# A change to a kernel

A Trainium2 kernel in raw Bass. Each change is traced through the code before it is run; then its result is given, and at the end why.

## The inputs

From the reference program:

~~~python
D_MODEL = 1024
BATCH = 1
SEQ = 512
DEPTH = 2
N_EVEN = (DEPTH + 1) // 2
N_ODD = DEPTH // 2
M_WIDTH = D_MODEL // 2
M_HEADS = 4
M_HEAD_DIM = M_WIDTH // M_HEADS
M_CONV = 4
QKV_BLOCK = 4
M_CHUNK = 64
S_WIDTH = D_MODEL // 2
S_GROUP = 16
S_GROUPS = S_WIDTH // S_GROUP
S_STATE = 64
DT_MIN = 1e-3
DT_MAX = 1e-1
IN_EVEN = 2 * M_WIDTH + S_WIDTH
MIX_EVEN = M_WIDTH + S_WIDTH
H_EXPAND = 128
H_HEADS = D_MODEL // H_EXPAND
H_WIDTH = H_HEADS * H_EXPAND
H_CHUNK = 64
IN_ODD = 4 * H_WIDTH
D_FF = -(-8 * D_MODEL // (3 * 256)) * 256
EPS = 1e-6
GRID_W = 64
CHUNK = 128
Q_BLOCK = 128
N_HEADS = 8
N_KV_HEADS = 2
HEAD_DIM = 64
GQA_GROUP = N_HEADS // N_KV_HEADS
ATTN_WIDTH = N_HEADS * HEAD_DIM
KV_WIDTH = N_KV_HEADS * HEAD_DIM
SG_HEADS = 8
SG_HEAD_DIM = 64
SG_WIDTH = SG_HEADS * SG_HEAD_DIM
MIX_WIDTH = ATTN_WIDTH + SG_WIDTH
IN_WIDTH = ATTN_WIDTH + 2 * KV_WIDTH + 2 * SG_WIDTH
D_FF_2 = 2816
CONV_W = 3
ROPE_THETA = 10000.0
_drawn_inputs = setup_inputs
def setup_inputs(seed=0):
    out = dict(first_inputs(seed))
    for name, value in second_inputs(seed + 1).items():
        if name != "x":
            out[name + "_2"] = value
    return out
def setup_inputs(seed=0):
    import zlib
    import numpy as np
    out = dict(_drawn_inputs(seed))
    spreads = {}
    factors = {'ab_conv_b': 3.871,
     'ab_a_re': 8.0,
     'ab_b_glu': 8.0,
     'c_lb_raw': 7.497,
     'q_norm_g_2': 7.096,
     'k_norm_g_2': 7.112,
     'sg_norm_g_2': 6.507,
     'sg_b_2': 3.343,
     'conv_b_2': 5.971}
    for name, (base, spread) in spreads.items():
        noise = np.random.default_rng([zlib.crc32(name.encode()), seed]).standard_normal(out[name].shape)
        drawn = base * np.exp(spread * noise) if base else spread * noise
        out[name] = __import__('jax').numpy.asarray(drawn.astype(out[name].dtype))
    for name, factor in factors.items():
        out[name] = (out[name] * factor).astype(out[name].dtype)
    return out
~~~

## The kernel

This version passes the check below. Parts that the changes do not touch are left out, as marked.

~~~python
from contextlib import ExitStack, contextmanager
import numpy as np
import concourse.bass as bass
from concourse import mybir
F32 = mybir.dt.float32
F32R = mybir.dt.float32r
ALU = mybir.AluOpType
ACT = mybir.ActivationFunctionType
AX = mybir.AxisListType
P = 128
SEQ = 512
D = 1024
KD = D // P
TT = SEQ // P
D_FF = 2816
KF = D_FF // P
EPS = 1e-6
RING = 4
AHEAD = 3
SLAB_K = 8
# ... lines 21 to 27 left out
HEAD = 64
# ... lines 29 to 37 left out
    at = 0
# ... lines 39 to 48 left out
def constants():
# ... lines 50 to 63 left out
    inv = (1.0 / (np.float32(10000.0) ** (np.arange(0, 32, 2, dtype=np.float32) / np.float32(32)))).astype(np.float32)
# ... lines 65 to 76 left out
class Count:
    def __init__(self):
        self.seen, self.shift = {}, {}
    def __call__(self, sem, by=1):
        self.seen[sem.name] = self.seen.get(sem.name, 0) + by
        return self.now(sem)
    def now(self, sem):
        value = self.seen.get(sem.name, 0)
        return value if sem.name not in self.shift else self.shift[sem.name] + value
    @contextmanager
    def loop(self, eng, times, per):
        before = dict(self.seen)
        with eng.Fori(0, times) as i:
            self.shift = {sem.name: i * by for sem, by in per}
# ... lines 91 to 93 left out
        want = {sem.name: by for sem, by in per}
# ... lines 95 to 97 left out
def program(nc, a, upto):
    ctx = ExitStack()
    with ctx:
        top = [-(-nc.sbuf_base // 64) * 64]
        def place(name, shape, dt=F32, at=None):
            size = 4 * int(np.prod(shape[1:]))
            if at is None:
                at = top[0]
                top[0] += -(-size // 32) * 32
                assert top[0] <= nc.sbuf_usable_end, (name, top[0])
            return nc.alloc_sbuf_tensor_at(name, list(shape), dt, offset=at)
        def sem(name):
            return ctx.enter_context(nc.semaphore(name))
        w_raw = place("w_raw", [P, RING, SLAB_K, P])
        w_hi = place("w_hi", [P, RING, SLAB_K, P], F32R)
        w_lo = place("w_lo", [P, RING, SLAB_K, P], F32R)
        x = place("x", [P, KD, SEQ])
        H0 = top[0]
        h_hi = place("h_hi", [P, KD, SEQ], F32R)
        h_lo = place("h_lo", [P, KD, SEQ], F32R)
        M0 = top[0]
        hid_hi = place("hid_hi", [P, KF, SEQ], F32R)
        hid_lo = place("hid_lo", [P, KF, SEQ], F32R)
        M1 = top[0]
        par = place("par", [P, ROW_BLOCKS * P])
        lead = place("lead", [P, 3 * P])
        shifted, ident, ones = lead[:, 0:2 * P], lead[:, P:2 * P], lead[:, 2 * P:3 * P]
        early = place("early", [P, 32 + 4 * P + 2 * P + SEQ + P + 1])
        quad = early[:, 0:32]
        pick = early[0:M_HEADS, 32:32 + 4 * P].rearrange("k (h m) -> k h m", h=M_HEADS)
        causal = early[:, 544:672]
        causal_c = early[:, 672:800]
        restart = early[:, 800:1312]
# ... lines 131 to 138 stand in the diff
        lstm_wif = place("lstm_wif", [P, 12, 8])
        lstm_bif = place("lstm_bif", [M_HEADS, 2])
        lb = place("lb", [P, 8, 8])
        def m(name, shape, kb, dt=F32):
            assert M0 + 1024 * kb + 4 * int(np.prod(shape[1:])) <= M1, name
            return place(name, shape, dt, at=M0 + int(1024 * kb))
        def hm(name, shape, kb):
            assert H0 + 1024 * kb + 4 * int(np.prod(shape[1:])) <= M0, name
            return place(name, shape, F32, at=H0 + int(1024 * kb))
# ... lines 148 to 150 left out
        sq_ab = m("sq_ab", [P, KD, SEQ], 0)
        sq_in = m("sq_in", [P, KD, SEQ], 64)
        y_mix = m("y_mix", [P, KD, SEQ], 64)
        sq_mix = m("sq_mix", [P, KD, SEQ], 0)
        y_ffn = hm("y_ffn", [P, KD, SEQ], 0)
        sq_ffn = hm("sq_ffn", [P, KD, SEQ], 16)
# ... lines 157 to 230 left out
        bank = [ctx.enter_context(nc.psum_tensor(f"bank{b}", [P, 512], F32)) for b in range(8)]
        us_dram = nc.dram_tensor("us_dram", [4 * P, STEP, CH], F32, kind="Internal").ap()
        ys_dram = nc.dram_tensor("ys_dram", [4 * P, STEP, CH], F32, kind="Internal").ap()
        bank_free = [sem(f"bank{b}_free") for b in range(8)]
        raw_full = [sem(f"raw{s}_full") for s in range(RING)]
        hi_done = sem("hi_done")
        lo_done = sem("lo_done")
        slab_done = sem("slab_done")
        lead_in, x_in, early_in, rows_in = sem("lead_in"), sem("x_in"), sem("early_in"), sem("rows_in")
        s5_in_sem, lstm_in = sem("s5_in"), sem("lstm_in")
# ... lines 241 to 247 stand in the diff
        scalar_step = sem("scalar_step")
        def five(name):
            return {k: sem(f"{name}_{k}") for k in ("pe_to_vector", "pe_to_scalar", "vector_to_pe",
                                                     "scalar_to_pe", "vector_to_scalar", "scalar_to_vector")}
        prep, s5, lstm, hgrn, att = five("prep"), five("s5"), five("lstm"), five("hgrn"), five("att")
        us_stored, us_loaded, ys_stored, ys_loaded = (sem(k) for k in ("us_stored", "us_loaded", "ys_stored", "ys_loaded"))
        late_in, us_ready, ys_ready = sem("late_in"), sem("us_ready"), sem("ys_ready")
        out_turned, out_ready, out_stored = sem("out_turned"), sem("out_ready"), sem("out_stored")
# ... lines 256 to 259 left out
        parts = [["ab_in", "ab_glu", "ab_out"], ["ffn1", "ffn2"], ["c_in", "c_out"], ["ffn1", "ffn2"],
                 ["s_in", "s_out"], ["up", "down"], ["s_in", "s_out"], ["up", "down"]][:upto]
# ... lines 262 to 264 left out
        N_SLABS = sum(SIZE[s] for part in parts for s in part)
        def col(name, i=0):
            c = ROWS[name] + i
            return par[:, c:c + 1]
        def col_at(name, i):
            return par[:, bass.ds(i + ROWS[name], 1)]
        block = ctx.enter_context(nc.Block())
        @block.sync
        def _(sp):
# ... lines 274 to 276 left out
            slab = [0]
            def load(src):
                s = slab[0] % RING
                if slab[0] >= RING:
                    sp.wait_ge(lo_done, n(lo_done))
                sp.dma_start(w_raw[:, s, 0:src.shape[1]], src).then_inc(raw_full[s], 16)
# ... lines 283 to 341 left out
        def _(pool):
            n = Count()
            def load_rows(src, first):
                at = 0
                while at < src.shape[0]:
                    r = (first + at) % P
                    k = min(P - r, src.shape[0] - at)
                    pool.dma_start(rows[r:r + k, (first + at) // P, 0:src.shape[1]] if src.shape[1] == P else None,
                                   src[at:at + k]).then_inc(rows_in, 16)
                    row_dmas[0] += 1
                    at += k
            def twice(src, first):
                r, b = first % P, first // P
                for h in range(2):
                    pool.dma_start(rows[r:r + src.shape[0], b, HEAD * h:HEAD * h + HEAD], src).then_inc(rows_in, 16)
# ... lines 357 to 368 left out
            for i in range(2):
                first = ROWS["up_conv"] + i * 4 * 2 * KF
                load_rows(a["conv_w_2"][i].rearrange("t (k p) -> (t k) p", p=P), first)
                load_rows(a["conv_b_2"][i].rearrange("(k p) -> k p", p=P), first + 3 * 2 * KF)
# ... lines 373 to 375 left out
            for v, (first, second) in enumerate(((b_re, b_im), (b_im, b_re))):
                pool.dma_start(s5_b[0:STATE, v], first).then_inc(s5_in_sem, 16)
                pool.dma_start(s5_b[STATE:P, v], second).then_inc(s5_in_sem, 16)
            for v, (first, second) in enumerate(((c_re, c_im), (c_im, c_re))):
# ... lines 380 to 383 left out
            for v, key in enumerate(("ab_wq", "ab_wk", "ab_wv")):
                pool.dma_start(lstm_w4[:, v], a[key][0].rearrange("n d e -> (n d) e").rearrange("(t p) e -> p t e", p=P))\
                    .then_inc(lstm_in, 16)
            pool.dma_start(lstm_wif[:], a["ab_w_if"][0].rearrange("(k p) g -> p k g", p=P)).then_inc(lstm_in, 16)
# ... lines 388 to 393 stand in the diff
            by_step = us_dram.rearrange("(g p) i c -> i p g c", p=GW)
            for i in range(STEP):
                k = STEP - 1 - i
                pool.dma_start(u_step[GW * k:GW * k + GW], by_step[i]).then_inc(us_loaded, 16)
            pool.wait_ge(ys_ready, 1)
            by_step = ys_dram.rearrange("(g p) j c -> j p g c", p=GW)
            for j in range(STEP):
# ... lines 401 to 409 stand in the diff
                for h in range(8):
                    pool.dma_start(sgb[HEAD * (h % 2):HEAD * (h % 2) + HEAD, h // 2],
# ... lines 412 to 417 stand in the diff
            at = {"slab": 0, "bank": 0}
            def take(b):
                pe.wait_ge(bank_free[b], n(bank_free[b]))
                return bank[b]
            def product(hi, lo, slabs, tiles):
                for _ in range(tiles):
                    out = take(at["bank"] % RING)
                    kt = 0
                    for many in slabs:
                        s = at["slab"] % RING
                        pe.wait_ge(lo_done, n(lo_done))
                        for k in range(many):
                            for w, v in ((w_hi, hi), (w_lo, hi), (w_hi, lo)):
                                mm = nc.tensor.matmul(out[:], w[:, s, k], v[:, kt],
                                                      start=(kt == 0 and w is w_hi and v is hi),
                                                      stop=(kt == sum(slabs) - 1 and v is lo))
                            kt += 1
                        mm.then_inc(slab_done, 1)
                        at["slab"] += 1
                    at["bank"] += 1
            def products(hi, lo, slabs, tiles):
                times = tiles // RING
                per = [(lo_done, RING * len(slabs))] + [(bank_free[b], 1) for b in range(RING)]
                if times == 1:
                    product(hi, lo, slabs, RING)
                    return
                with n.loop(pe, times, per):
# ... lines 445 to 456 stand in the diff
                out = take(k % RING)
                for t in range(TT):
                    mm = nc.tensor.transpose(out[:, t * P:(t + 1) * P], x_tok[:, t, k * P:(k + 1) * P], ident)
                mm.then_inc(x_turned, 1)
            pe.wait_ge(rows_in, 16 * row_dmas[0])
            for b in range(ROW_BLOCKS):
                out = take(4 + b % 4)
                r = block_rows(b)
                nc.tensor.transpose(out[:, 0:r], rows[0:r, b], ident[0:r, 0:r]).then_inc(par_turned, 1)
            def s5_prepare():
                pe.wait_ge(s5_in_sem, 16 * 9)
                for v in range(2):
                    out = take(5 + v)
                    for b in range(4):
                        mm = nc.tensor.transpose(out[:, b * P:(b + 1) * P], s5_crow[:, v, b], ident)
                    mm.then_inc(prep["pe_to_vector"], 1)
                pe.wait_ge(prep["vector_to_pe"], n(prep["vector_to_pe"]))
                for i in range(GROUPS // 4):
                    out = take(4 + i % 4)
                    for g in range(4):
                        mm = nc.tensor.transpose(out[:, g * P:(g + 1) * P],
                                                 s5_q[:, 4 * i + g].rearrange("p k w -> p (k w)"), ident)
                    mm.then_inc(prep["pe_to_scalar"], 1)
                pe.wait_ge(prep["vector_to_pe"], n(prep["vector_to_pe"]))
                out = take(4)
# ... lines 482 to 519 left out
            def lstm_run():
# ... lines 521 to 539 left out
                out = take(6)
                for t in range(TT):
                    mm = nc.tensor.transpose(out[:, 4 * t:4 * t + 4], rowv[:, 7, t * P:(t + 1) * P], ident[0:4, 0:4])
                mm.then_inc(lstm["pe_to_vector"], 1)
                pe.wait_ge(lstm["scalar_to_pe"], n(lstm["scalar_to_pe"]))
                for h in range(M_HEADS):
                    for v, row in ((0, 3), (1, 5)):
                        out = take(4 + v)
                        nc.tensor.matmul(out[:], pick[:, h], rowv[:, row], start=True, stop=True)\
                            .then_inc(lstm["pe_to_scalar"], 1)
                    for t in range(TT):
                        out = take(6 + t % 2)
                        nc.tensor.matmul(out[:, 0:SEQ - t * P], km[:, h, t * P:(t + 1) * P], qm[:, h, t * P:SEQ],
                                         start=True, stop=True).then_inc(lstm["pe_to_vector"], 1)
                    num, den = take(0), take(1)
                    for t in range(TT):
                        pe.wait_ge(lstm["vector_to_pe"], n(lstm["vector_to_pe"]))
                        nc.tensor.matmul(num[:, t * P:SEQ], vt[:, h, t], sc_m[:, t, t * P:SEQ], start=(t == 0), stop=(t == 3))
                        mm = nc.tensor.matmul(den[:, t * P:SEQ], ones, sc_m[:, t, t * P:SEQ], start=(t == 0), stop=(t == 3))
                    mm.then_inc(lstm["pe_to_vector"], 1)
                    out = take(2)
                    pe.wait_ge(lstm["vector_to_pe"], n(lstm["vector_to_pe"]))
                    nc.tensor.matmul(out[:], ones, lstm_t[:, 2], start=True, stop=True).then_inc(lstm["pe_to_vector"], 1)
                    out = take(3)
                    pe.wait_ge(lstm["scalar_to_pe"], n(lstm["scalar_to_pe"]))
                    nc.tensor.matmul(out[:], ones, lstm_t[:, 0], start=True, stop=True).then_inc(lstm["pe_to_scalar"], 1)
# ... lines 566 to 573 stand in the diff
                lstm_run()
                pe.wait_ge(h_ready, n(h_ready, 8))
                products(h_hi, h_lo, [8], 8)
# ... lines 577 to 591 stand in the diff
                    pe.wait_ge(hgrn["scalar_to_pe"], n(hgrn["scalar_to_pe"]))
                    for t in range(TT):
                        mm = nc.tensor.transpose(out[:, t * P:(t + 1) * P], c_i[:, t * P:(t + 1) * P], ident)
                    mm.then_inc(hgrn["pe_to_scalar"], 1)
                    out = take(5)
                    pe.wait_ge(hgrn["vector_to_pe"], n(hgrn["vector_to_pe"]))
                    for t in range(TT):
                        mm = nc.tensor.transpose(out[:, t * P:(t + 1) * P], c_k[:, t * P:(t + 1) * P], ident)
                    mm.then_inc(hgrn["pe_to_scalar"], 1)
                    out = take(6)
# ... lines 602 to 605 left out
                    u = take(0), take(1)
# ... lines 607 to 612 left out
                    out = take(2)
# ... lines 614 to 621 left out
                    out = take(3)
                    pe.wait_ge(hgrn["scalar_to_pe"], n(hgrn["scalar_to_pe"]))
                    nc.tensor.matmul(out[:], ones, c_o[:], start=True, stop=True).then_inc(hgrn["pe_to_scalar"], 1)
                pe.wait_ge(h_ready, n(h_ready, C_HEADS))
# ... lines 626 to 634 stand in the diff
                    for h in range(4):
                        mm = nc.tensor.transpose(out[:, h * P:(h + 1) * P], sgw[:, 4 * v + h], ident)
                    mm.then_inc(att["pe_to_scalar"], 1)
                pe.wait_ge(att["scalar_to_pe"], n(att["scalar_to_pe"]))
                out = take(6)
                for t in range(TT):
                    mm = nc.tensor.transpose(out[:, t * P:(t + 1) * P], va[:, t * P:(t + 1) * P], ident)
                mm.then_inc(att["pe_to_scalar"], 1)
                for t in range(TT):
                    out = take((7, 4, 5, 6)[t])
                    for f in range(4):
                        mm = nc.tensor.transpose(out[:, f * P:(f + 1) * P], vva[:, f, t * P:(t + 1) * P], ident)
                    mm.then_inc(att["pe_to_scalar"], 1)
                for t in range(5):
                    out = take(4 + 2 * (t % 2))
                    pe.wait_ge(att["scalar_to_pe"], n(att["scalar_to_pe"]))
                    nc.tensor.matmul(out[:], halves, g_t[:, t % 2], start=True, stop=True).then_inc(att["pe_to_scalar"], 1)
                    out = take(5 + 2 * (t % 2))
# ... lines 653 to 655 left out
                out = take(6)
                nc.tensor.matmul(out[:], swap, qa[:, 4], start=True, stop=True).then_inc(att["pe_to_vector"], 1)
                for j in range(4):
                    out = take(j)
# ... lines 660 to 667 left out
                def scores(u):
# ... lines 669 to 671 left out
                    out = take(4 + u % 2)
# ... lines 673 to 675 left out
                for u in range(8 * TT):
# ... lines 677 to 679 left out
                    out = take(6 + u % 2)
                    pe.wait_ge(att["vector_to_pe"], n(att["vector_to_pe"]))
                    for s in range(TT):
                        mm = nc.tensor.transpose(out[:, s * P:(s + 1) * P], prob[:, u % 2, s * P:(s + 1) * P], ident)
                    mm.then_inc(att["pe_to_scalar"], 1)
                    if t == TT - 1:
                        if h % 2 == 0:
                            o = take(h // 2)
# ... lines 688 to 692 left out
                        mm.then_inc(att["pe_to_scalar"], 1)
                for v in range(2):
                    sums(g_t, 4)
                pe.wait_ge(h_ready, n(h_ready, KD))
# ... lines 697 to 704 stand in the diff
                         lambda: gated(1), lambda: conv_ffn(1)][:upto]:
                part()
            pe.wait_ge(x_ready, KD * (1 + upto))
            for t in range(TT):
                for v in range(2):
                    out = take(4 + (2 * t + v) % 4)
                    for k in range(4):
                        mm = nc.tensor.transpose(out[:, k * P:(k + 1) * P], x[:, 4 * v + k, t * P:(t + 1) * P], ident)
                    mm.then_inc(out_turned, 1)
        @block.scalar
        def _(act):
            n = Count()
            at = {"split": 0, "bank": 0}
            def split():
                if at["split"] < N_SLABS:
                    s = at["split"] % RING
                    act.wait_ge(raw_full[s], n(raw_full[s], 16))
                    nc.scalar.activation(w_hi[:, s], w_raw[:, s], ACT.Copy).then_inc(hi_done, 1)
                    at["split"] += 1
            def slab():
                act.wait_ge(slab_done, n(slab_done))
                split()
            def turns(times, slabs, body, extra=()):
                dry = at["split"] + times * slabs > N_SLABS
                k = times - dry
                if k > 1:
                    per = [(slab_done, slabs)] + [(raw_full[s], 16 * slabs // RING) for s in range(RING)] + list(extra)
                    with n.loop(act, k, per) as i:
                        body(i)
                    at["split"] += (k - 1) * slabs
                elif k:
                    body(0)
                if dry:
                    body(times - 1)
            def turned_bank():
                at["bank"] += 1
                return (at["bank"] - 1) % RING
            def squares(src, dst, wait=None):
                for k in range(src.shape[1]):
# ... lines 744 to 755 stand in the diff
                            slab()
                        b = (first + t) % RING
                        k = bass.ds(i * RING + t, 1)
                        nc.scalar.activation(sq[:, k], bank[b][:].unsqueeze(1), ACT.Square).then_inc(sq_ready, 1)
                        nc.scalar.activation(y[:, k], bank[b][:].unsqueeze(1), ACT.Copy).then_inc(bank_free[b], 1)
                turns(2, RING * slabs, body)
                at["bank"] += KD
                deviation(D)
            def s5_prepare():
# ... lines 765 to 769 left out
                nc.scalar.activation(s5_r8[:], v[1], ACT.Exp, scale=float(STEP))
# ... lines 771 to 801 left out
            def lstm_run():
# ... lines 803 to 805 left out
                for k in range(4):
                    for v, (dst, scale) in enumerate(((qm, 1.0), (km, float(P) ** -0.5), (vf, 1.0), (vt, 1.0))):
                        act.wait_ge(lstm["pe_to_scalar"], n(lstm["pe_to_scalar"]))
                        to = dst[:, k] if v < 3 else dst[:, k].rearrange("p t w -> p (t w)")
                        nc.scalar.activation(to, bank[4 + v][:], ACT.Copy, scale=scale).then_inc(bank_free[4 + v], 1)
# ... lines 811 to 814 left out
                nc.scalar.activation(r[2], bank[5][0:M_HEADS, :], ACT.Abs, bias=f_b).then_inc(scalar_step, 1)
                nc.scalar.activation(r[1], bank[5][0:M_HEADS, :], ACT.Identity, bias=f_b).then_inc(bank_free[5], 1)
                nc.scalar.activation(r[0], bank[4][0:M_HEADS, :], ACT.Identity, bias=i_b).then_inc(bank_free[4], 1)
                act.wait_ge(scalar_step, n(scalar_step))
                nc.scalar.activation(r[3], r[2], ACT.Exp, scale=-1.0).then_inc(scalar_step, 1)
                act.wait_ge(scalar_step, n(scalar_step))
                nc.scalar.activation(r[4], r[3], ACT.Ln, bias=1.0).then_inc(lstm["scalar_to_vector"], 1)
                act.wait_ge(lstm["vector_to_scalar"], n(lstm["vector_to_scalar"]))
                nc.scalar.activation(r[5], r[4], ACT.Exp, scale=-1.0).then_inc(lstm["scalar_to_pe"], 1)
                for h in range(M_HEADS):
# ... lines 825 to 832 left out
                    nc.scalar.activation(lstm_t[:, 0], lstm_t[:, 3], ACT.Square).then_inc(lstm["scalar_to_pe"], 1)
# ... lines 834 to 855 left out
            def ffn(i):
# ... lines 857 to 859 left out
                def body(i):
# ... lines 861 to 867 left out
            def c():
# ... lines 869 to 874 left out
                for dst, func in ((qc, ACT.Silu), (fc, ACT.Sigmoid), (ic, ACT.Copy), (gc, ACT.Silu)):
                    def body(i):
                        for t in range(RING):
                            slab()
                            b = (first + t) % RING
                            nc.scalar.activation(dst[:, bass.ds(i * RING + t, 1)], bank[b][:].unsqueeze(1), func)\
                                .then_inc(bank_free[b], 1)
                    turns(2, RING, body)
                    at["bank"] += 8
                with n.loop(act, C_HEADS, [(hgrn["vector_to_scalar"], 2), (hgrn["pe_to_scalar"], 4)]) as h:
                    nc.scalar.activation(c_i[:].unsqueeze(1), ic[:, bass.ds(h, 1)], ACT.Copy).then_inc(hgrn["scalar_to_pe"], 1)
# ... lines 886 to 890 left out
                    nc.scalar.activation(tmp[:, 1], c_d[:], ACT.Exp, scale=-1.0).then_inc(hgrn["scalar_to_vector"], 1)
# ... lines 892 to 896 left out
                    act.wait_ge(hgrn["pe_to_scalar"], n(hgrn["pe_to_scalar"]))
                    nc.scalar.activation(c_o[:], bank[2][:], ACT.Square).then_inc(hgrn["scalar_to_pe"], 1)
                    act.wait_ge(hgrn["pe_to_scalar"], n(hgrn["pe_to_scalar"]))
                    nc.scalar.activation(tmp[:, 2], bank[3][:], ACT.Sqrt, bias=eps[:, 0:1], scale=1.0 / P)\
# ... lines 901 to 907 stand in the diff
                    b = turned_bank()
                    dst = qa[:, t] if t < 5 else va[:] if t == 5 else ua[:, t - 6] if t < 10 else vva[:, t - 10]
                    nc.scalar.activation(dst, bank[b][:], ACT.Copy if t < 6 else ACT.Gelu_apprx_tanh).then_inc(bank_free[b], 1)
                act.drain().then_inc(att["scalar_to_pe"], 1)
# ... lines 912 to 922 left out
                for t in range(5):
                    nc.scalar.activation(g_t[:, t % 2], qa[:, t], ACT.Square).then_inc(att["scalar_to_pe"], 1)
                    act.wait_ge(att["pe_to_scalar"], n(att["pe_to_scalar"]))
                    nc.scalar.activation(g_t[:, 2 + t % 2], bank[4 + 2 * (t % 2)][:], ACT.Sqrt, bias=eps[:, 0:1], scale=1.0 / HEAD)\
                        .then_inc(att["scalar_to_vector"], 1)
                act.wait_ge(att["vector_to_scalar"], n(att["vector_to_scalar"]))
                nc.scalar.activation(g_small[:, 0:32], g_small[:, 0:32], ACT.Sqrt, bias=eps[:, 0:1], scale=1.0 / HEAD)\
                    .then_inc(att["scalar_to_vector"], 1)
                def exps(u):
                    act.wait_ge(att["vector_to_scalar"], n(att["vector_to_scalar"]))
                    nc.scalar.activation(prob[:, u % 2], bank[4 + u % 2][:], ACT.Exp, bias=g_small[:, 34 + u % 2:35 + u % 2],
                                         scale=HEAD ** -0.5, accum_out=g_small[:, 36 + u % 2:37 + u % 2])\
# ... lines 935 to 948 left out
                act.drain().then_inc(scalar_step, 1)
                act.wait_ge(scalar_step, n(scalar_step))
                squares(oa, g_t)
                deviation(4 * P)
# ... lines 953 to 967 stand in the diff
                def body(j):
                    for p in range(2):
                        for v in range(2):
                            slab()
                            k = j * 2 + (p + v * KF + base)
                            nc.scalar.activation(tmp[:, 2 * p + v], bank[(first + 2 * p + v) % RING][:], ACT.Identity,
                                                 scale=col_at("up_conv", k + 2 * KF), bias=col_at("up_conv", k + 6 * KF))\
                                .then_inc(act_for_dve, 1)
                        act.wait_ge(dve_for_act, n(dve_for_act))
# ... lines 977 to 983 stand in the diff
            act.wait_ge(par_ready, 1)
            act.wait_ge(lstm_in, 16 * 6)
            for part in [ab, lambda: ffn(0), c, lambda: ffn(1), lambda: gated(0), lambda: conv_ffn(0),
                         lambda: gated(1), lambda: conv_ffn(1)][:upto]:
                part()
        @block.vector
        def _(dve):
            n = Count()
            at = {"split": 0, "bank": 0}
            def split():
                if at["split"] < N_SLABS:
                    s = at["split"] % RING
                    dve.wait_ge(hi_done, n(hi_done))
                    nc.vector.tensor_tensor(w_lo[:, s], w_raw[:, s], w_hi[:, s].bitcast(F32), ALU.subtract).then_inc(lo_done, 1)
                    at["split"] += 1
            def turns(times, slabs, body, extra=()):
                dry = at["split"] + times * slabs > N_SLABS
                k = times - dry
                if k > 1:
                    with n.loop(dve, k, [(slab_done, slabs), (hi_done, slabs)] + list(extra)) as i:
                        body(i)
                    at["split"] += (k - 1) * slabs
                elif k:
                    body(0)
                if dry:
                    body(times - 1)
            def step(ins):
                ins.then_inc(vector_step, 1)
                n(vector_step)
            def settle(s=vector_step):
                dve.wait_ge(s, n.now(s))
            def own(ins, s):
                ins.then_inc(s, 1)
                n(s)
            def flag(s):
                dve.drain().then_inc(s, 1)
            def tt(out, x0, x1, op):
                step(nc.vector.tensor_tensor(out, x0, x1, op))
            def ts(out, x0, s1, s2, op0, op1):
                if op1 is None:
                    step(nc.vector.tensor_scalar(out, x0, s1, None, op0))
                else:
                    step(nc.vector.tensor_scalar(out, x0, s1, s2, op0, op1))
            def stt(out, x0, sc, x1, op0, op1):
# ... lines 1028 to 1036 stand in the diff
                settle()
                for j, src in enumerate(srcs):
                    own(nc.vector.tensor_tensor(h_lo[:, k0 + j], src, h_hi[:, k0 + j].bitcast(F32), ALU.subtract), h_ready)
# ... lines 1040 to 1059 stand in the diff
                    n(slab_done)
            def leave(slabs):
                def body(i):
                    only_split(RING * slabs)
                turns(2, RING * slabs, body)
                at["bank"] += KD
            def s5_prepare():
# ... lines 1067 to 1069 left out
                for j in range(2):
                    dve.wait_ge(prep["pe_to_vector"], n(prep["pe_to_vector"]))
                    step(nc.vector.tensor_copy(s5_c[:, j], bank[5 + j][:].rearrange("p (g w) -> p g w", g=GROUPS)))
# ... lines 1073 to 1078 left out
                ts(v[3], v[2], 1.0 / TWO_PI, ROUND, ALU.mult, ALU.add)
                settle()
                ts(v[3], v[3], -ROUND, None, ALU.add, None)
                settle()
                stt(v[4], v[3], -PI_HIGH, v[2], ALU.mult, ALU.add)
                settle()
                stt(v[4], v[3], -PI_MID, v[4], ALU.mult, ALU.add)
# ... lines 1086 to 1162 left out
                nc.vector.tensor_tensor(s5_q[:], s5_q[:], s5_big[:], ALU.add).then_inc(prep["vector_to_pe"], 1)
# ... lines 1164 to 1207 left out
            def s5_run():
# ... lines 1209 to 1240 left out
                for t in range(4):
                    split()
                    dve.wait_ge(slab_done, n(slab_done))
# ... lines 1244 to 1250 left out
            def lstm_run():
# ... lines 1252 to 1286 left out
                for h in range(M_HEADS):
# ... lines 1288 to 1290 left out
                    for t in range(TT):
                        nc.vector.tensor_scalar(lstm_t[:, t, t * P:SEQ], e_m[:, 0, t * P:SEQ], g_col[:, t, h:h + 1], 0.0,
                                                ALU.add, ALU.min).then_inc(lstm["vector_to_scalar"], 1)
# ... lines 1294 to 1339 left out
            def ffn(i):
                normal_h(x, ("norm", 32 * i + 16))
                first = at["bank"]
                def body(j):
                    for p in range(2):
                        only_split(2)
                        g, u = (first + 2 * p) % RING, (first + 2 * p + 1) % RING
                        dve.wait_ge(slab_done, n.now(slab_done))
# ... lines 1348 to 1362 left out
            def c():
# ... lines 1364 to 1387 left out
                for j in range(4):
                    def body(i):
# ... lines 1390 to 1444 left out
            def gated(i):
# ... lines 1446 to 1488 left out
                for j in range(4):
                    dve.wait_ge(att["pe_to_vector"], n(att["pe_to_vector"]))
                    tt(tmp[:, j].rearrange("p (c w) -> p c w", c=TT), bank[j][:].rearrange("p (c w) -> p c w", c=TT),
                       sgb[:, j].unsqueeze(1).to_broadcast([P, TT, P]), ALU.add)
# ... lines 1493 to 1496 left out
                def maxima(u):
                    dve.wait_ge(att["pe_to_vector"], n(att["pe_to_vector"]))
                    step(nc.vector.tensor_reduce(g_small[:, 32 + u % 2:33 + u % 2], bank[4 + u % 2][:], AX.X, ALU.max))
# ... lines 1500 to 1503 left out
                for u in range(8 * TT):
# ... lines 1505 to 1508 left out
                    step(nc.vector.reciprocal(g_small[:, 38 + u % 2:39 + u % 2], g_small[:, 36 + u % 2:37 + u % 2]))
# ... lines 1510 to 1514 left out
                normal_h(ua, ("sg_gain", 4 * i), 4)
                add_result(1)
            def add_result(slabs):
                first = at["bank"]
                def body(i):
                    for t in range(RING):
                        only_split(slabs)
                        b = (first + t) % RING
                        dve.wait_ge(slab_done, n.now(slab_done))
                        k = bass.ds(i * RING + t, 1)
                        own(nc.vector.tensor_tensor(x[:, k], x[:, k], bank[b][:].unsqueeze(1), ALU.add), x_ready)
                        flag(bank_free[b])
                turns(2, RING * slabs, body, [(x_ready, RING)])
                at["bank"] += KD
            def conv_ffn(i):
                normal_h(x, ("ffn_norm", 8 * i))
                first = at["bank"]
                base = i * 8 * KF
                def body(j):
                    for p in range(2):
                        only_split(2)
                        for v in range(2):
                            b = (first + 2 * p + v) % RING
                            k = j * 2 + (p + v * KF + base)
                            c_ = tmp[:, 2 * p + v]
                            dve.wait_ge(act_for_dve, n(act_for_dve))
                            stt(c_[:, 1:SEQ], bank[b][:, 0:SEQ - 1], col_at("up_conv", k), c_[:, 1:SEQ], ALU.mult, ALU.add)
                            settle()
                            ins = nc.vector.scalar_tensor_tensor(c_[:, 0:SEQ - 1], bank[b][:, 1:SEQ],
                                                                 col_at("up_conv", k + 4 * KF), c_[:, 0:SEQ - 1], ALU.mult, ALU.add)
                            if v == 0:
                                ins.then_inc(dve_for_act, 1)
                            else:
                                step(ins)
                        settle()
                        dve.wait_ge(act_for_dve, n(act_for_dve))
                        kk = bass.ds(j * 2 + p, 1)
# ... lines 1552 to 1555 left out
                        own(nc.vector.tensor_tensor(hid_lo[:, kk], tmp[:, 2 * p + 1:2 * p + 2], hid_hi[:, kk].bitcast(F32),
# ... lines 1557 to 1563 left out
            nc.vector.memset(eps[:], EPS).then_inc(eps_ready, 1)
            for b in range(8):
                flag(bank_free[b])
            for k in range(KD):
# ... lines 1568 to 1571 left out
                own(dve.drain(), x_ready)
# ... lines 1573 to 1610 left out
~~~

## The check

Each version is built for the chip and then run in the instruction-level simulator with its race detector on. The run must end, and the outputs must be finite and agree with the reference within bounds. A version can fail by a data race, a semaphore race, a deadlock, NaN or inf, wrong values, a read of memory that it has not written, or a refusal by the build. The simulator fills memory that was never written with NaN and refuses most reads of bytes that still belong to an earlier tile.

## Change 1, to the kernel above

~~~diff
--- before.py
+++ after.py
@@ -131,8 +131,10 @@
         swap = early[:, 1312:1440]
         sign = early[:, 1440:1441]
         eps = place("eps", [P, 1])
-        rstd = place("rstd", [P, SEQ])
-        rinv = place("rinv", [P, SEQ])
+        sq_sum = place("sq_sum", [P, SEQ])
+        dev = place("dev", [P, TT])
+        inv = place("inv", [P, TT])
+        warm = place("warm", [P, 1])
         tmp = place("tmp", [P, 4, SEQ])
         small = place("small", [P, 256])
         lstm_w4 = place("lstm_w4", [P, 3, 4, 4])
@@ -241,7 +243,8 @@
         x_turned, x_ready = sem("x_turned"), sem("x_ready")
         par_turned, par_ready = sem("par_turned"), sem("par_ready")
         eps_ready = sem("eps_ready")
-        sq_ready, stat_ready, std_ready = sem("sq_ready"), sem("stat_ready"), sem("std_ready")
+        sq_ready, sum_ready, stat_ready, std_ready = (sem(k) for k in ("sq_ready", "sum_ready", "stat_ready", "std_ready"))
+        inv_ready, scale_ready, pool_step = sem("inv_ready"), sem("scale_ready"), sem("pool_step")
         h_ready, hid_ready, evac_ready = sem("h_ready"), sem("hid_ready"), sem("evac_ready")
         act_for_dve, dve_for_act = sem("ffn_scalar_to_vector"), sem("ffn_vector_to_scalar")
         vector_step = sem("vector_step")
@@ -388,6 +391,16 @@
             for v in range(2):
                 pool.dma_start(lstm_bif[:, v:v + 1], a["ab_b_if"][0, M_HEADS * v:M_HEADS * v + M_HEADS].unsqueeze(1))\
                     .then_inc(lstm_in, 16)
+            def add_squares(sq):
+                n(sq_ready, 1)
+                for k in range(1, KD - 1):
+                    pool.wait_ge(sq_ready, n(sq_ready))
+                    if k > 1:
+                        pool.wait_ge(pool_step, n(pool_step))
+                    nc.gpsimd.tensor_tensor(sq_sum[:], sq[:, 0] if k == 1 else sq_sum[:], sq[:, k], ALU.add)\
+                        .then_inc(pool_step if k < KD - 2 else sum_ready, 1)
+                n(sq_ready, 1)
+            add_squares(sq_ab)
             pool.wait_ge(us_ready, 1)
             pool.dma_start(us_dram.rearrange("(k p) i c -> p k i c", p=P), us[:]).then_inc(us_stored, 16)
             pool.wait_ge(us_stored, 16)
@@ -401,9 +414,15 @@
                 pool.dma_start(by_step[j], ys_step[GW * j:GW * j + GW]).then_inc(ys_stored, 16)
             pool.wait_ge(ys_stored, 16 * STEP)
             pool.dma_start(ys[:], ys_dram.rearrange("(k p) j c -> p k (j c)", p=P)).then_inc(ys_loaded, 16)
+            for part, norms in enumerate(((sq_mix,), (sq_in, sq_ffn), (sq_in, sq_mix), (sq_in, sq_ffn), (sq_in,))):
+                if part < upto:
+                    for sq in norms:
+                        add_squares(sq)
             for i in range(2):
                 if upto <= 4 + 2 * i:
                     break
+                if i:
+                    add_squares(sq_ffn)
                 pool.wait_ge(x_ready, 8 * (5 + 2 * i))
                 pool.dma_start(late[:], a["late"]).then_inc(late_in, 16)
                 pool.dma_start(sgw[:], a["sg_w_2"][i].rearrange("h p q -> p h q")).then_inc(late_in, 16)
@@ -412,6 +431,9 @@
                                    a["sg_b_2"][i, h].partition_broadcast(HEAD)).then_inc(late_in, 16)
                 pool.dma_start(sgn[:], a["sg_norm_g_2"][i].rearrange("h d -> (h d)").partition_broadcast(P))\
                     .then_inc(late_in, 16)
+                n(sq_ready, 8)
+                if upto > 5 + 2 * i:
+                    add_squares(sq_in)
         @block.tensor
         def _(pe):
             n = Count()
@@ -445,12 +467,46 @@
                     product(hi, lo, slabs, RING)
                 at["slab"] += (times - 1) * RING * len(slabs)
                 at["bank"] += (times - 1) * RING
-            def sums(squares, tiles, ready=None):
+            def group(hi, lo):
+                outs = [take((at["bank"] + t) % RING) for t in range(AHEAD)]
+                for k in range(KD):
+                    pe.wait_ge(h_ready, n(h_ready))
+                    for t in range(AHEAD):
+                        s = (at["slab"] + t) % RING
+                        if k == 0:
+                            pe.wait_ge(lo_done, n(lo_done))
+                        for w, v in ((w_hi, hi), (w_lo, hi), (w_hi, lo)):
+                            mm = nc.tensor.matmul(outs[t][:], w[:, s, k], v[:, k], start=(k == 0 and w is w_hi and v is hi),
+                                                  stop=(k == KD - 1 and v is lo))
+                        if k == KD - 1:
+                            mm.then_inc(slab_done, 1)
+                at["slab"] += AHEAD
+                at["bank"] += AHEAD
+            def from_h(tiles):
+                group(h_hi, h_lo)
+                product(h_hi, h_lo, [KD], -(AHEAD - tiles) % RING)
+                if tiles - AHEAD >= RING:
+                    products(h_hi, h_lo, [KD], (tiles - AHEAD) // RING * RING)
+            def sums(squares, tiles):
                 out = take(4)
-                for k in range(tiles):
-                    pe.wait_ge(sq_ready, n(sq_ready))
-                    mm = nc.tensor.matmul(out[:], ones, squares[:, k], start=(k == 0), stop=(k == tiles - 1))
+                if tiles == KD:
+                    pe.wait_ge(sum_ready, n(sum_ready))
+                    n(sq_ready, KD - 1)
+                    terms = [sq_sum[:], squares[:, KD - 1]]
+                else:
+                    terms = [squares[:, k] for k in range(tiles)]
+                pe.wait_ge(sq_ready, n(sq_ready, 1 if tiles == KD else tiles))
+                for t in range(TT):
+                    for k, term in enumerate(terms):
+                        mm = nc.tensor.matmul(out[:, t:t + 1], term[:, t * P:(t + 1) * P], ones[:, 0:1], start=(k == 0),
+                                              stop=(k == len(terms) - 1))
                 mm.then_inc(stat_ready, 1)
+                out = take(5)
+                pe.wait_ge(inv_ready, n(inv_ready))
+                for t in range(TT):
+                    mm = nc.tensor.matmul(out[:, t * P:(t + 1) * P], inv[:, t:t + 1].to_broadcast([P, P]), ident,
+                                          start=True, stop=True)
+                mm.then_inc(scale_ready, 1)
             pe.wait_ge(lead_in, 16)
             pe.wait_ge(x_in, 16)
             for k in range(KD):
@@ -566,8 +622,7 @@
             def ab():
                 s5_prepare()
                 sums(sq_ab, KD)
-                pe.wait_ge(h_ready, n(h_ready, KD))
-                products(h_hi, h_lo, [8], 12)
+                from_h(12)
                 s5_run()
                 pe.wait_ge(h_ready, n(h_ready, 4))
                 product(h_hi, h_lo, [4], 4)
@@ -577,15 +632,13 @@
                 sums(sq_mix, KD)
             def ffn(i):
                 sums(sq_in, KD)
-                pe.wait_ge(h_ready, n(h_ready, KD))
-                products(h_hi, h_lo, [8], 2 * KF)
+                from_h(2 * KF)
                 pe.wait_ge(hid_ready, n(hid_ready, KF))
                 products(hid_hi, hid_lo, DOWN, 8)
                 sums(sq_ffn, KD)
             def c():
                 sums(sq_in, KD)
-                pe.wait_ge(h_ready, n(h_ready, KD))
-                products(h_hi, h_lo, [8], 32)
+                from_h(32)
                 per = [(hgrn["scalar_to_pe"], 3), (hgrn["vector_to_pe"], 3)] + [(bank_free[b], 1) for b in range(7)]
                 with n.loop(pe, C_HEADS, per):
                     out = take(4)
@@ -626,9 +679,8 @@
                 products(h_hi, h_lo, [8], 8)
                 sums(sq_mix, KD)
             def gated(i):
-                sums(sq_in, KD)
-                pe.wait_ge(h_ready, n(h_ready, KD))
-                product(h_hi, h_lo, [8], 14)
+                sums(sq_ffn if i else sq_in, KD)
+                from_h(14)
                 pe.wait_ge(late_in, n(late_in, 16 * 11))
                 for v in range(2):
                     out = take(4 + v)
@@ -697,8 +749,7 @@
                 products(h_hi, h_lo, [8], 8)
             def conv_ffn(i):
                 sums(sq_in, KD)
-                pe.wait_ge(h_ready, n(h_ready, KD))
-                products(h_hi, h_lo, [8], 2 * KF)
+                from_h(2 * KF)
                 pe.wait_ge(hid_ready, n(hid_ready, KF))
                 products(hid_hi, hid_lo, DOWN, 8)
             for part in [ab, lambda: ffn(0), c, lambda: ffn(1), lambda: gated(0), lambda: conv_ffn(0),
@@ -744,12 +795,15 @@
                     if wait is not None:
                         act.wait_ge(wait, n(wait))
                     nc.scalar.activation(dst[:, k], src[:, k], ACT.Square).then_inc(sq_ready, 1)
+            def load_root():
+                nc.scalar.activation(warm[:], eps[:], ACT.Sqrt)
             def deviation(width):
                 act.wait_ge(stat_ready, n(stat_ready))
-                nc.scalar.activation(rstd[:], bank[4][:], ACT.Sqrt, bias=eps[:, 0:1], scale=1.0 / width)\
+                nc.scalar.activation(dev[:], bank[4][:, 0:TT], ACT.Sqrt, bias=eps[:, 0:1], scale=1.0 / width)\
                     .then_inc(std_ready, 1)
             def leave(y, sq, slabs):
                 first = at["bank"]
+                load_root()
                 def body(i):
                     for t in range(RING):
                         for _ in range(slabs):
@@ -901,7 +955,8 @@
                         .then_inc(hgrn["scalar_to_vector"], 1)
                 leave(y_mix, sq_mix, 1)
             def gated(i):
-                squares(x, sq_in, x_ready)
+                if i == 0:
+                    squares(x, sq_in, x_ready)
                 deviation(D)
                 for t in range(14):
                     slab()
@@ -953,15 +1008,23 @@
                 act.wait_ge(att["vector_to_scalar"], n(att["vector_to_scalar"]))
                 squares(ua, g_t)
                 deviation(4 * P)
-                stay(1)
-            def stay(slabs):
+                stay(1, sq_in)
+            def stay(slabs, sq):
+                load_root()
                 def body(i):
-                    for _ in range(RING * slabs):
-                        slab()
-                turns(2, RING * slabs, body)
+                    for t in range(RING):
+                        for _ in range(slabs - 1):
+                            slab()
+                        act.wait_ge(slab_done, n(slab_done))
+                        if sq is not None:
+                            act.wait_ge(x_ready, n(x_ready))
+                        split()
+                        if sq is not None:
+                            k = bass.ds(i * RING + t, 1)
+                            nc.scalar.activation(sq[:, k], x[:, k], ACT.Square).then_inc(sq_ready, 1)
+                turns(2, RING * slabs, body, [(x_ready, RING)] if sq is not None else [])
                 at["bank"] += KD
             def conv_ffn(i):
-                squares(x, sq_in, x_ready)
                 deviation(D)
                 first = at["bank"]
                 base = i * 8 * KF
@@ -977,7 +1040,7 @@
                         nc.scalar.activation(tmp[:, 2 * p], tmp[:, 2 * p], ACT.Silu).then_inc(act_for_dve, 1)
                 turns(KF // 2, RING, body, [(dve_for_act, 2)])
                 at["bank"] += 2 * KF
-                stay(3)
+                stay(3, sq_ffn if i == 0 else None)
             act.wait_ge(eps_ready, 1)
             for _ in range(AHEAD):
                 split()
@@ -1028,9 +1091,9 @@
                 step(nc.vector.scalar_tensor_tensor(out, x0, sc, x1, op0, op1))
             def inverse():
                 dve.wait_ge(std_ready, n(std_ready))
-                step(nc.vector.reciprocal(rinv[:], rstd[:]))
-                settle()
+                nc.vector.reciprocal(inv[:], dev[:]).then_inc(inv_ready, 1)
                 flag(bank_free[4])
+                dve.wait_ge(scale_ready, n(scale_ready))
             def parts_of_h(srcs, k0):
                 for j, src in enumerate(srcs):
                     ts(h_hi[:, k0 + j], src, 1.0, None, ALU.mult, None)
@@ -1040,20 +1103,24 @@
                 settle(h_ready)
             def normal_h(src, gain, k0=0):
                 inverse()
-                for k in range(0, src.shape[1], 4):
-                    for j in range(4):
-                        stt(tmp[:, j], src[:, k + j], col(gain[0], gain[1] + k + j), rinv[:], ALU.mult, ALU.mult)
-                    settle()
-                    parts_of_h([tmp[:, j] for j in range(4)], k0 + k)
+                for k in range(0, src.shape[1], 2):
+                    ts_ = [tmp[:, (k + j) % 4] for j in range(2)]
+                    for j in range(2):
+                        stt(ts_[j], src[:, k + j], col(gain[0], gain[1] + k + j), bank[5][:], ALU.mult, ALU.mult)
+                    settle()
+                    parts_of_h(ts_, k0 + k)
+                flag(bank_free[5])
             def add_normal(y, gain):
                 inverse()
-                for k in range(0, KD, 4):
-                    for j in range(4):
-                        stt(tmp[:, j], y[:, k + j], col("norm", gain + k + j), rinv[:], ALU.mult, ALU.mult)
-                    settle()
-                    for j in range(4):
-                        own(nc.vector.tensor_tensor(x[:, k + j], x[:, k + j], tmp[:, j], ALU.add), x_ready)
-                    settle(x_ready)
+                for k in range(0, KD, 2):
+                    for j in range(2):
+                        stt(tmp[:, (k + j) % 4], y[:, k + j], col("norm", gain + k + j), bank[5][:], ALU.mult, ALU.mult)
+                    settle()
+                    for j in range(2):
+                        own(nc.vector.tensor_tensor(x[:, k + j], x[:, k + j], tmp[:, (k + j) % 4], ALU.add), x_ready)
+                    if k:
+                        settle(x_ready)
+                flag(bank_free[5])
             def only_split(slabs):
                 for _ in range(slabs):
                     split()
~~~

### Trace

1. The hunks in order.
   - Placement: `rstd` and `rinv` go; `sq_sum` [P,512], `dev` and `inv` [P,4] and `warm` [P,1] arrive.
   - Semaphores: `sum_ready`, `inv_ready`, `scale_ready` and `pool_step` arrive.
   - Pool: `add_squares` is defined and called for `sq_ab`, the norms of parts 0 to 4, `sq_ffn`, and `sq_in` after the late loads.
   - PE: `group`, `from_h` and a new `sums` using banks 4 and 5; callers are changed; `gated(1)` sums `sq_ffn`.
   - ACT: `load_root`; `deviation` reads 4 columns; `stay(slabs, sq)` squares x during the output product; `conv_ffn` and `gated(1)` lose their `squares`.
   - DVE: `inverse` is short; `normal_h` and `add_normal` read bank 5 and work in pairs.

2. Space and legality. Two 2 KiB rows become one plus a few small ones, so space shrinks. `nc.gpsimd.tensor_tensor` touches only SBUF. `stt(..., bank[5][:], ...)` has one PSUM input, and the Trainium skill's PSUM page allows VectorE one. The statistic matmul has a 128-column stationary `term` and moving `ones[:, 0:1]`, output [128,1]: legal.

3. Statistics values. With `tiles == KD`, for each t the terms run k = 0..1 with `start` at k == 0. The four groups share bank 4; each start clears the bank's written bits but not its data, and each group is finished before the next begins, so no partial sum is lost. The scale matmul gives out[i,j] = sum over p of inv[p,t]·ident[p,j] = inv[j,t] on every partition, which is what the old `rinv` held.

4. Pool counts. One call with sq_ready at 0: k=1 waits 2, k=2 waits 3, ..., k=6 waits 7, and the last `n(sq_ready, 1)` makes 8. `pool_step` rises for k=1..5 and is awaited for k=2..6, five each. `sum_ready` rises at k=6. PE waits `sum_ready`, then sq_ready 8, and adds tile 7. Is `sq_sum` overwritten while PE reads it? The next squares are issued by ACT after `deviation` waited on `stat_ready`, which rides the last statistic matmul; closed. The 4-tile sums in `gated` add 8, matched by `n(sq_ready, 8)`.

5. Tile counts. `-(AHEAD - tiles) % RING`: tiles 12 give 3+1+8, 44 give 3+1+40, 32 give 3+1+28, 14 give 3+3+8. All agree. `group` holds three banks and three ring slots, and needs three `lo_done` before its first `slab_done`.

6. DVE pairs. In `add_normal`, k=0 uses tmp 0,1 and skips `settle(x_ready)`; k=2 uses tmp 2,3 and settles; k=4 rewrites tmp 0,1 after that settle. Closed. Bank 5 is released by `flag(bank_free[5])`, a drain, after the last read.

7. x_ready counts on ACT. `gated(0)` squares bring it to 40, as the Pool's `8 * (5 + 2 * i)` agrees. `stay(1, sq_in)` waits 41..48, `stay(3, sq_ffn)` 49..56, and `gated(1)`'s stay 57..64. The loop's `(x_ready, RING)` matches 4 per trip. The values are right; what each wait stands in front of is the next matter.

8. The order in `stay`:
   `act.wait_ge(slab_done, n(slab_done))`, `act.wait_ge(x_ready, n(x_ready))`, `split()`.
   Who produces that x_ready? `add_result` on DVE:
   `only_split(slabs)`, `dve.wait_ge(slab_done, ...)`, `own(... x[:, k] ..., x_ready)`.
   And `only_split` runs `split()`, which does `dve.wait_ge(hi_done, n(hi_done))`, before the add. `hi_done` comes only from ACT's `split()`. Can the two wait on each other?

9. By hand, in `gated(0)`, s_out, slabs = 1, counting splits from S, the slabs consumed before s_out. ACT starts with `for _ in range(AHEAD): split()` and one split per slab, so hi_done = S + 3 on entry. DVE makes its own initial splits in lines left out. If it also starts with AHEAD, its splits stand at S + 3.
   Tile 0, DVE: `split()` waits hi_done ≥ S + 4, and only after that does it add tile 0 and raise x_ready to 41.
   Tile 0, ACT: waits slab_done S + 1, which PE reaches since lo_done S + 1 is there; then waits x_ready ≥ 41; only after that does `split()` raise hi_done to S + 4.
   Each waits for the other.

10. Does the old order avoid this? The removed `stay` called `slab()`: wait slab_done, then split, with no x_ready. hi_done S + 4 then came from slab_done alone, and DVE proceeded. So the cycle is new.

11. Could DVE lag ACT by a split, so that tile 0 needs only hi_done S + 3? The initial DVE splits are left out. With `group`, in `ffn` DVE calls `only_split(2)` and then waits on slab_done, while PE needs three lo_done first, so the lead must be at least one; leads of one or two are not excluded by printed lines. However, the two `turns` share the dry test `at["split"] + times * slabs > N_SLABS`, the per-slab splits pair one for one, and AHEAD is the ring's lead, so equal leads are the consistent reading.

12. `stay(3, sq_ffn)` for conv_ffn(0): ACT does two full `slab()` calls, then the third waits x_ready before its split, while DVE's `only_split(3)` needs that third hi_done. Same cycle, though `gated(0)` meets it first. Splits are still real there, because many slabs remain before N_SLABS.

13. Remaining places. `sq_ffn` lies over h_lo, whose last PE reads precede the down product's slab_done. `sq_in` is written in s_out after PE's slab_done, hence after all `h_ready`. `late` for i = 1 waits x_ready 56, after all hid reads. `warm` is never read, and `eps_ready` precedes `load_root`. No fault seen in these.

14. Weighing. The only fault found is the ACT/DVE cycle: the x_ready wait sits before the `split()` whose `hi_done` DVE needs to produce that x_ready. It depends on no timing, only on an equal initial lead, which the unseen line most likely sets. The forecast is a hang in `gated(0)`'s output product.

Verdict before the run: it deadlocks (chance of passing: 14 in 100).

### Result

The version deadlocked.

~~~text
DeadlockException: Deadlock detected!
simulate(): machine quiescent with 42 timeline(s) still parked — deadlock:
  core 0 I-11247: parked on SemWait { wait: SyncWait { sync_type: semaphore, id: 112, ant_name: Some("hi_done"), wait_mode: sem_ge_reg, wait_value: None, wait_reg: Some("DVE_tmp_11244") }, receive_overhead_ns: 7 }
  core 0 I-12592: parked on SemWait { wait: SyncWait { sync_type: semaphore, id: 113, ant_name: Some("lo_done"), wait_mode: sem_ge_reg, wait_value: None, wait_reg: Some("SP_tmp_645") }, receive_overhead_ns: 0 }
  core 0 I-1264: parked on SemWait { wait: SyncWait { sync_type: semaphore, id: 126, ant_name: Some("sq_ready"), wait_mode: sem_ge_imm, wait_value: Some(82), wait_reg: None }, receive_overhead_ns: 35 }
  core 0 I-12724: parked on SemWait { wait: SyncWait { sync_type: semaphore, id: 122, ant_name: Some("x_ready"), wait_mode: sem_ge_reg, wait_value: None, wait_reg: Some("Activation_tmp_8286") }, receive_overhead_ns: 4 }
  core 0 I-4764: parked on SemWait { wait: SyncWait { sync_type: semaphore, id: 113, ant_name: Some("lo_done"), wait_mode: sem_ge_reg, wait_value: None, wait_reg: Some("PE_tmp_4761") }, receive_overhead_ns: 29 }
[cut]
~~~

## Trying a fix

Steps 8 to 10 found it. The message's Activation wait on `x_ready` and DVE wait on `hi_done` are that cycle; `sq_ready` 82 is Pool's first wait for `gated(0)`'s new squares. The repair tried here splits before awaiting x, in both `stay` calls (step 12).

~~~diff
--- before.py
+++ after.py
@@ -1014,11 +1014,8 @@
                 def body(i):
                     for t in range(RING):
-                        for _ in range(slabs - 1):
+                        for _ in range(slabs):
                             slab()
-                        act.wait_ge(slab_done, n(slab_done))
                         if sq is not None:
                             act.wait_ge(x_ready, n(x_ready))
-                        split()
-                        if sq is not None:
                             k = bass.ds(i * RING + t, 1)
                             nc.scalar.activation(sq[:, k], x[:, k], ACT.Square).then_inc(sq_ready, 1)
~~~

ACT now raises `hi_done` from `slab_done` alone, so DVE can split, add the tile and raise `x_ready`; only the square waits for x. The waits per trip and their counts are unchanged, so the loop's totals still agree. The remaining risk is a fault later than `gated(0)`'s output product: the reuse of h_lo by `sq_ffn`, the Pool's last counts, or the final dry trip. These agree on the printed lines, which outweighs what is left out. Chance of passing: 87 in 100.

The patched version passed the check.

The run confirms the order of `split()` and the `x_ready` wait in the simulator; the patched version was not run on a chip. The patch cures the fault and keeps every new square. Two phrases of the forecast are too narrow. For "from `slab_done` alone": `split()` also waits on `raw_full`. For "only the square waits for x": ACT's next `slab()` stands behind that wait too.

## Why change 1 failed

An engine may not wait for a result before it raises the semaphore that the result's producer must pass first. The rule comes from the code's wait order: `add_result` is the same in the kernel before the change, and there `stay` used plain `slab()`, which never waited on `x_ready`. A chip would hang too: the Trainium skill's page on debugging hangs names unsatisfiable semaphore waits as a cause.

The trace in hindsight. The forecast was right, and for the real cause. Steps 8 and 9 decided it, and both hold.

Recounts agree: `x_ready` 40 before the product and 41 at tile 0, five `pool_step` rises against five waits, and tile splits 3+1+8, 3+1+40, 3+1+28 and 3+3+8.

Step 10 is too narrow where it has `hi_done` S + 4 come "from slab_done alone": `split()` waits on `raw_full` as well. Its conclusion, that the cycle is new, stands.

Step 11 rested on a left-out line, the vector engine's initial splits. The parked pair on `hi_done` and `x_ready` settles that doubt in favour of equal leads, likely three each.

Step 12's second cycle, in `conv_ffn(0)` with three slabs, was not reached in the failing version. The patched version lacks it, because the third `slab()` now splits before the `x_ready` wait.

To carry over. When a wait is inserted before a step that feeds another engine, check whether raising the awaited semaphore needs this step, directly or through other engines. Run the first trip with both engines' split leads written down.
